# Residual stream turned token-major by DVE block transposes and a DRAM round trip, and the inter-block residual normalisation spread over later steps

A Trainium2 kernel in raw Bass, reviewed for correctness before it was run.

## The reference

~~~python
import jax, jax.numpy as jnp
from jax import lax
import numpy as np
D_MODEL = 1024
BATCH = 1
SEQ = 512
DEPTH = 1
HEAD_DIM = 64
N_HEADS = 8
N_KV_HEADS = 2
GROUP = N_HEADS // N_KV_HEADS
WINDOW = 128
BLOCK = 128
ATTN_SCALE = HEAD_DIM ** -0.5
ATTN_WIDTH = N_HEADS * HEAD_DIM
KV_WIDTH = N_KV_HEADS * HEAD_DIM
CONV_GROUPS = 8
CONV_WIDTH = CONV_GROUPS * 64
CONV_K = 3
IN_WIDTH = ATTN_WIDTH + 2 * KV_WIDTH + 3 * CONV_WIDTH + 2 * D_MODEL
D_FF = 2816
FFN_CONV_K = 3
NORM_EPS = 1e-5
def rms_norm(x, g):
    xf = x.astype(jnp.float32)
    y = xf * lax.rsqrt(jnp.mean(xf * xf, axis=-1, keepdims=True) + NORM_EPS)
    return (y * g.astype(jnp.float32)).astype(x.dtype)
def causal_depthwise_conv(x, w):
    k_width, ch = w.shape
    return lax.conv_general_dilated(
        x, w[:, None, :].astype(x.dtype), window_strides=(1,), padding=((k_width - 1, 0),),
        dimension_numbers=("NWC", "WIO", "NWC"), feature_group_count=ch)
def sliding_window_attention(q, k, v, sinks):
    b, s, _ = q.shape
    nb = s // BLOCK
    q = q.reshape(b, nb, BLOCK, N_KV_HEADS, GROUP, HEAD_DIM)
    k = k.reshape(b, nb, BLOCK, N_KV_HEADS, HEAD_DIM)
    v = v.reshape(b, nb, BLOCK, N_KV_HEADS, HEAD_DIM)
    def with_prev(t):
        prev = jnp.pad(t, ((0, 0), (1, 0), (0, 0), (0, 0), (0, 0)))[:, :-1]
        return jnp.concatenate([prev, t], axis=2)
    kw, vw = with_prev(k), with_prev(v)
    scores = jnp.einsum("bnqhgd,bnkhd->bnhgqk", q, kw).astype(jnp.float32) * ATTN_SCALE
    qi = jnp.arange(BLOCK)[:, None]
    kj = jnp.arange(2 * BLOCK)[None, :]
    dist = qi + BLOCK - kj
    band = (dist >= 0) & (dist < WINDOW)
    real = (jnp.arange(nb)[:, None, None] > 0) | (kj[None] >= BLOCK)
    mask = band[None] & real
    scores = jnp.where(mask[None, :, None, None], scores, -jnp.inf)
    sink = jnp.broadcast_to(sinks.astype(jnp.float32).reshape(1, 1, N_KV_HEADS, GROUP, 1, 1),
                            scores.shape[:-1] + (1,))
    probs = jax.nn.softmax(jnp.concatenate([scores, sink], axis=-1), axis=-1)[..., :-1]
    out = jnp.einsum("bnhgqk,bnkhd->bnqhgd", probs.astype(v.dtype), vw)
    return out.reshape(b, s, ATTN_WIDTH)
def first_inputs(seed: int = 0) -> dict:
    key = jax.random.key(seed)
    ks = jax.random.split(key, 16)
    f32 = jnp.float32
    def nrm(k, shape, scale):
        return jax.random.normal(k, shape, f32) * scale
    return {
        "x": nrm(ks[0], (BATCH, SEQ, D_MODEL), 1.0),
        "mix_norm": 1.0 + nrm(ks[1], (DEPTH, D_MODEL), 0.02),
        "w_in": nrm(ks[2], (DEPTH, D_MODEL, IN_WIDTH), D_MODEL ** -0.5),
        "b_in": nrm(ks[3], (DEPTH, IN_WIDTH), 0.02),
        "sinks": nrm(ks[4], (DEPTH, N_HEADS), 0.5),
        "conv_w": nrm(ks[5], (DEPTH, CONV_K, CONV_WIDTH), CONV_K ** -0.5),
        "w_attn_branch": nrm(ks[6], (DEPTH, ATTN_WIDTH, D_MODEL), ATTN_WIDTH ** -0.5),
        "w_conv_branch": nrm(ks[7], (DEPTH, CONV_WIDTH, D_MODEL), CONV_WIDTH ** -0.5),
        "w_out": nrm(ks[8], (DEPTH, D_MODEL, D_MODEL), D_MODEL ** -0.5),
        "ffn_norm": 1.0 + nrm(ks[9], (DEPTH, D_MODEL), 0.02),
        "w_up": nrm(ks[10], (DEPTH, D_MODEL, 2 * D_FF), D_MODEL ** -0.5),
        "ffn_conv_w": nrm(ks[11], (DEPTH, FFN_CONV_K, 2 * D_FF), FFN_CONV_K ** -0.5),
        "w_down": nrm(ks[12], (DEPTH, D_FF, D_MODEL), D_FF ** -0.5),
        "final_norm": 1.0 + nrm(ks[13], (D_MODEL,), 0.02),
    }
def first_block(x, mix_norm, w_in, b_in, sinks, conv_w, w_attn_branch, w_conv_branch, w_out,
              ffn_norm, w_up, ffn_conv_w, w_down, final_norm):
    h = x
    splits = np.cumsum([ATTN_WIDTH, KV_WIDTH, KV_WIDTH, CONV_WIDTH, CONV_WIDTH, CONV_WIDTH, D_MODEL])
    for l in range(DEPTH):
        xn = rms_norm(h, mix_norm[l])
        proj = jnp.einsum("bsd,dp->bsp", xn, w_in[l]) + b_in[l]
        q, k, v, cb, cc, cx, ga, gc = jnp.split(proj, splits, axis=-1)
        attn = sliding_window_attention(q, k, v, sinks[l])
        conv = cb * causal_depthwise_conv(cc * cx, conv_w[l])
        merged = (jax.nn.sigmoid(ga) * jnp.einsum("bsc,cd->bsd", attn, w_attn_branch[l])
                  + jax.nn.sigmoid(gc) * jnp.einsum("bsc,cd->bsd", conv, w_conv_branch[l]))
        h = h + jnp.einsum("bsd,de->bse", merged, w_out[l])
        hn = rms_norm(h, ffn_norm[l])
        up = causal_depthwise_conv(jnp.einsum("bsd,df->bsf", hn, w_up[l]), ffn_conv_w[l])
        gate, val = jnp.split(up, 2, axis=-1)
        h = h + jnp.einsum("bsf,fd->bsd", jax.nn.silu(gate) * val, w_down[l])
    return rms_norm(h, final_norm)
DEPTH_2 = 2
CHUNK = 64
MIX_WIDTH = D_MODEL
ATT_HEADS = 8
ATT_HEAD_DIM = 64
ATT_WIDTH = ATT_HEADS * ATT_HEAD_DIM
LEFT_CHUNKS = 8
BAND = (LEFT_CHUNKS + 1) * CHUNK
REL_CLIP = 256
RET_HEADS = 4
RET_HEAD_DIM = 128
RET_WIDTH = RET_HEADS * RET_HEAD_DIM
SPLIT_WIDTHS = (ATT_WIDTH, ATT_WIDTH, ATT_WIDTH, ATT_WIDTH,
                RET_WIDTH, RET_WIDTH, RET_WIDTH, RET_WIDTH)
IN_WIDTH_2 = sum(SPLIT_WIDTHS)
EPS = 1e-6
ROPE_BASE = 10000.0
NEG_INF = -1e30
def rms_norm_2(x, gain=None):
    xf = x.astype(jnp.float32)
    y = xf * lax.rsqrt(jnp.mean(xf * xf, axis=-1, keepdims=True) + EPS)
    if gain is not None:
        y = y * gain.astype(jnp.float32)
    return y.astype(x.dtype)
def rotary_tables(positions, dim):
    inv_freq = 1.0 / (ROPE_BASE ** jnp.linspace(0.0, 1.0, dim // 2, dtype=jnp.float32))
    ang = positions.astype(jnp.float32)[:, None] * inv_freq[None, :]
    return jnp.cos(ang), jnp.sin(ang)
def apply_rotary(t, cos, sin):
    t1, t2 = jnp.split(t, 2, axis=-1)
    c = cos[None, :, None, :]
    s = sin[None, :, None, :]
    return jnp.concatenate([t1 * c - t2 * s, t1 * s + t2 * c], axis=-1)
def chunked_rel_attention(q, k, v, rel_bias):
    b, s, h, dh = q.shape
    nc = s // CHUNK
    qc = q.astype(jnp.float32).reshape(b, nc, CHUNK, h, dh)
    pad = ((0, 0), (LEFT_CHUNKS * CHUNK, 0), (0, 0), (0, 0))
    kp = jnp.pad(k.astype(jnp.float32), pad).reshape(b, nc + LEFT_CHUNKS, CHUNK, h, dh)
    vp = jnp.pad(v.astype(jnp.float32), pad).reshape(b, nc + LEFT_CHUNKS, CHUNK, h, dh)
    kb = jnp.concatenate([kp[:, j:j + nc] for j in range(LEFT_CHUNKS + 1)], axis=2)
    vb = jnp.concatenate([vp[:, j:j + nc] for j in range(LEFT_CHUNKS + 1)], axis=2)
    scores = jnp.einsum("bnqhd,bnkhd->bnhqk", qc, kb) * (dh ** -0.5)
    q_off = jnp.arange(CHUNK)[:, None] + LEFT_CHUNKS * CHUNK
    k_off = jnp.arange(BAND)[None, :]
    dist = q_off - k_off
    bias = rel_bias.astype(jnp.float32)[:, jnp.clip(dist, -REL_CLIP, REL_CLIP) + REL_CLIP]
    key_pos = (jnp.arange(nc)[:, None] - LEFT_CHUNKS) * CHUNK + k_off
    valid = (key_pos >= 0)[None, :, None, None, :]
    scores = jnp.where(valid, scores + bias[None, None], NEG_INF)
    p = jax.nn.softmax(scores, axis=-1)
    out = jnp.einsum("bnhqk,bnkhd->bnqhd", p, vb)
    return out.reshape(b, s, h * dh)
def chunkwise_retention(q, k, v, cos, sin):
    b, s, h, dk = q.shape
    dv = v.shape[-1]
    nc = s // CHUNK
    q = apply_rotary(q.astype(jnp.float32), cos, sin)
    k = apply_rotary(k.astype(jnp.float32), cos, sin) * (dk ** -0.5)
    v = v.astype(jnp.float32)
    log_g = jnp.log1p(-jnp.exp2(-5.0 - jnp.arange(h, dtype=jnp.float32)))
    idx = jnp.arange(CHUNK, dtype=jnp.float32)
    intra_decay = jnp.exp(jnp.abs(idx[:, None] - idx[None, :])[None] * log_g[:, None, None])
    k_decay = jnp.exp((CHUNK - 1 - idx)[None, :] * log_g[:, None])
    q_decay = jnp.exp((idx + 1.0)[None, :] * log_g[:, None])
    chunk_decay = jnp.exp(CHUNK * log_g)
    qc = q.reshape(b, nc, CHUNK, h, dk)
    kc = k.reshape(b, nc, CHUNK, h, dk)
    vc = v.reshape(b, nc, CHUNK, h, dv)
    att = jnp.einsum("bnihd,bnjhd->bnhij", qc, kc) * intra_decay[None, None]
    o_intra = jnp.einsum("bnhij,bnjhe->bnihe", att, vc)
    kv = jnp.einsum("bnjhd,hj,bnjhe->bnhde", kc, k_decay, vc)
    def step(state, kv_n):
        return state * chunk_decay[None, :, None, None] + kv_n, state
    _, states = lax.scan(step, jnp.zeros((b, h, dk, dv), jnp.float32), jnp.moveaxis(kv, 1, 0))
    states = jnp.moveaxis(states, 0, 1)
    o_inter = jnp.einsum("bnihd,hi,bnhde->bnihe", qc, q_decay, states)
    o = rms_norm_2(o_intra + o_inter)
    return o.reshape(b, s, h * dv)
def hybrid_layer(x, norm_gain, w_in, w_out, rel_bias, cos, sin):
    b, s, _ = x.shape
    hn = rms_norm_2(x, norm_gain)
    proj = hn @ w_in.astype(hn.dtype)
    cuts = list(np.cumsum(SPLIT_WIDTHS)[:-1])
    aq, ak, av, ag, rq, rk, rv, rg = jnp.split(proj, cuts, axis=-1)
    ya = chunked_rel_attention(aq.reshape(b, s, ATT_HEADS, ATT_HEAD_DIM),
                               ak.reshape(b, s, ATT_HEADS, ATT_HEAD_DIM),
                               av.reshape(b, s, ATT_HEADS, ATT_HEAD_DIM), rel_bias)
    yr = chunkwise_retention(rq.reshape(b, s, RET_HEADS, RET_HEAD_DIM),
                             rk.reshape(b, s, RET_HEADS, RET_HEAD_DIM),
                             rv.reshape(b, s, RET_HEADS, RET_HEAD_DIM), cos, sin)
    y = jnp.concatenate([ya * jax.nn.silu(ag.astype(jnp.float32)),
                         yr * jax.nn.silu(rg.astype(jnp.float32))], axis=-1).astype(x.dtype)
    return x + y @ w_out.astype(x.dtype)
def second_inputs(seed: int = 0) -> dict:
    key = jax.random.key(seed)
    kx, kg, ki, ko, kb, kf = jax.random.split(key, 6)
    x = jax.random.normal(kx, (BATCH, SEQ, D_MODEL), jnp.float32)
    positions = jnp.arange(SEQ, dtype=jnp.int32)
    norm_gain = 1.0 + 0.02 * jax.random.normal(kg, (DEPTH_2, D_MODEL), jnp.float32)
    w_in = jax.random.normal(ki, (DEPTH_2, D_MODEL, IN_WIDTH_2), jnp.float32) * D_MODEL ** -0.5
    w_out = jax.random.normal(ko, (DEPTH_2, MIX_WIDTH, D_MODEL), jnp.float32) * MIX_WIDTH ** -0.5
    rel_bias = 0.1 * jax.random.normal(kb, (DEPTH_2, ATT_HEADS, 2 * REL_CLIP + 1), jnp.float32)
    final_gain = 1.0 + 0.02 * jax.random.normal(kf, (D_MODEL,), jnp.float32)
    return {"x": x, "positions": positions, "norm_gain": norm_gain, "w_in": w_in,
            "w_out": w_out, "rel_bias": rel_bias, "final_gain": final_gain}
def second_block(x, positions, norm_gain, w_in, w_out, rel_bias, final_gain):
    cos, sin = rotary_tables(positions, RET_HEAD_DIM)
    for layer in range(DEPTH_2):
        x = hybrid_layer(x, norm_gain[layer], w_in[layer], w_out[layer], rel_bias[layer], cos, sin)
    return rms_norm_2(x, final_gain)
def setup_inputs(seed=0):
    out = dict(first_inputs(seed))
    for name, value in second_inputs(seed + 1).items():
        if name != "x":
            out[name + "_2"] = value
    return out
def reference(
    x, mix_norm, w_in, b_in, sinks, conv_w, w_attn_branch, w_conv_branch, w_out, ffn_norm, w_up,
    ffn_conv_w, w_down, final_norm, positions_2, norm_gain_2, w_in_2, w_out_2, rel_bias_2,
    final_gain_2,
):
    x = first_block(
        x, mix_norm, w_in, b_in, sinks, conv_w, w_attn_branch, w_conv_branch, w_out, ffn_norm,
        w_up, ffn_conv_w, w_down, final_norm,
    )
    return second_block(
        x, positions_2, norm_gain_2, w_in_2, w_out_2, rel_bias_2, final_gain_2,
    )
_drawn_inputs = setup_inputs
def setup_inputs(seed=0):
    import zlib
    import numpy as np
    out = dict(_drawn_inputs(seed))
    spreads = {}
    factors = {'sinks': 7.599, 'ffn_norm': 2.922, 'rel_bias_2': 8.0, 'final_gain_2': 2.867}
    for name, (base, spread) in spreads.items():
        noise = np.random.default_rng([zlib.crc32(name.encode()), seed]).standard_normal(out[name].shape)
        drawn = base * np.exp(spread * noise) if base else spread * noise
        out[name] = __import__('jax').numpy.asarray(drawn.astype(out[name].dtype))
    for name, factor in factors.items():
        out[name] = (out[name] * factor).astype(out[name].dtype)
    return out
~~~

## The kernel before

This version passed the check below.

Parts that the change does not touch are left out, as marked.

~~~python
import numpy as np
import concourse.bass as bass
from concourse import mybir
from contextlib import ExitStack
def block_then_hybrid_layers(
    nc, x, mix_norm, w_in, b_in, sinks, conv_w, w_attn_branch, w_conv_branch, w_out, ffn_norm, w_up,
    ffn_conv_w, w_down, final_norm, positions_2, norm_gain_2, w_in_2, w_out_2, rel_rev, final_gain_2,
    const_a, const_d, out,
):
    F32 = mybir.dt.float32
    F32R = mybir.dt.float32r
    I32 = mybir.dt.int32
    ALU = mybir.AluOpType
    ACT = mybir.ActivationFunctionType
    class Counter:
        def __init__(self, sem):
            self.sem, self.n = sem, 0
    class Line(Counter):
        def __init__(self, sem):
            super().__init__(sem)
            self.items, self.past = [], {}
        def put(self, ins, after, done, step):
# ... lines 23 to 32 left out
        def play(self, e):
            for waits, ins, done, step in self.items:
                for sem, val in waits:
                    e.wait_ge(sem, val)
                i = ins(e)
                if done is not None:
                    i.then_inc(done.sem, step)
    def flat(toks):
        if toks is None:
# ... lines 42 to 48 left out
    with ctx:
        sem = lambda n: ctx.enter_context(nc.semaphore(n))
        PE, DV, AC, PO, SP = (Line(sem("s_" + n)) for n in ("pe", "dve", "act", "pool", "sp"))
# ... lines 52 to 60 left out
        NRAW, NW = 3, 4
        RAW = sb("raw", NRAW * 1024)
        WHI = sb("whi", NW * 1024, F32R)
        WLO = sb("wlo", NW * 1024, F32R)
        H = sb("h", 4096)
# ... lines 66 to 69 left out
        XTM = at("xtm", 4096, x1_off)
        RB = sb("rb", 512)
        CA = sb("ca", 200)
        ones_off = top[0]
        ONESR = sb("ones", 128, F32R)
        FOLD = at("fold", 128, ones_off)
        COLS = sb("cols", 288)
        STAT = sb("stat", 272)
        SMX = sb("smx", 64)
        ROT = sb("rot", 1024)
        DEC = sb("dec", 2048)
        TMP = sb("tmp", 3072)
# ... lines 82 to 88 left out
        XMH, XML, PA, PTA, ZC, ROWS, RX, MASK = pool_plan("a_", [
# ... lines 90 to 92 left out
        _, UB, CB = pool_plan("f_", [("sums", 2048, F32), ("u", 4 * 514, F32), ("c", 4 * 512, F32)])
# ... lines 94 to 97 left out
        SUMS = at("sums", 1024, pool_off)
        SQ = at("sq", 1024, pool_off + 4 * 1024)
        NRM = at("nrm", 96, pool_off + 4 * 4096)
        RB2 = at("rb2", 512, x1_off + 4 * (4096 + 5 * 512))
        RC = at("rc", 512, x1_off + 4 * (4096 + 6 * 512))
        RS = at("rs", 512, x1_off + 4 * (4096 + 7 * 512))
        GAIN = at("gain", 1024, x0_off)
        OUTB = at("outb", 4096, x0_off + 4 * 4096)
        DIAG = at("diag", 1024, pool_off + 4 * 4608, F32R)
        YB = at("yb", 512, pool_off - 4 * 512)
        PS = [ctx.enter_context(nc.psum_tensor(f"ps{i}", [128, 512], F32)) for i in range(8)]
        bank_free = {i: [] for i in range(8)}
        def claim(bank):
            free, bank_free[bank] = bank_free[bank], None
            assert free is not None, bank
            return free
        ONES = ONESR[:, :].bitcast(F32)
        IDENT = CA[:, 0:128]
        MASKN = MASK[:, :]
        INVF = CA[:, 128:129]
        SGN = CA[:, 129:130]
        TWOPI = CA[:, 130:131]
        AHEAD = CA[:, 131:195]
        TURN = [part * 2.0 ** (-12 * i - 12) for i, part in enumerate((0x28B, 0xE60, 0xDB9, 0x391, 0x054))]
        def f32(ap):
            return ap.bitcast(F32)
        def act(o, i, func=ACT.Copy, scale=1.0, bias=None, accum=None, after=()):
# ... lines 125 to 130 left out
        def tt(o, a, b, op, after=(), on=DV):
            return on.put(lambda e: e.tensor_tensor(o, a, b, op), after, on, 1)
        def stt(o, a, s, b, op0, op1, after=()):
            return DV.put(lambda e: e.scalar_tensor_tensor(o, a, s, b, op0, op1), after, DV, 1)
        def ts(o, a, s1, s2, op0, op1=None, after=(), on=DV):
            if op1 is None:
                return on.put(lambda e: e.tensor_scalar(o, a, s1, None, op0), after, on, 1)
# ... lines 138 to 140 left out
        def ttr(o, a, b, op0, op1, init, accum, after=()):
            return DV.put(lambda e: e.tensor_tensor_reduce(o, a, b, 1.0, init, op0, op1, accum), after, DV, 1)
        def blocks(o, i, after=()):
            return DV.put(lambda e: e.transpose(o, i), after, DV, 1)
        def add_up(o, i, after=()):
            return DV.put(lambda e: e.tensor_reduce(o, i, mybir.AxisListType.X, ALU.add), after, DV, 1)
        def memset(o, v, after=(), on=PO):
            return on.put(lambda e: e.memset(o, v), after, on, 1)
        def mm(o, l, r, start, stop, after=(), mark=False):
            return PE.put(lambda e: e.matmul(o, l, r, start=start, stop=stop), after, PE if mark else None, 1)
        def tr(o, i, ident, after=(), mark=False):
            return PE.put(lambda e: e.transpose(o, i, ident), after, PE if mark else None, 1)
        def dma(o, i, done, after=()):
            return SP.put(lambda e: e.dma_start(o, i), after, done, 16)
        agenda, step_no, n_prod = {}, [0], [0]
# ... lines 156 to 169 left out
        def at_once(work):
            for _ in work:
                pass
        def halves_later(hi, lo, src, after, free=()):
            th = act(hi, src, after=[after, free])
            yield 1
# ... lines 176 to 237 left out
        W = Stream()
# ... lines 239 to 265 left out
        T = Slots([TMP[:, 512 * i:512 * i + 512] for i in range(5)])
        def tiles(a):
            return a.rearrange("p (t c) -> p t c", c=128)
        def rsqrt_of(src, n, scale, eps, after, on=DV, c=None):
            c = cols(3 * n) if c is None else c
            v, y, a = c[:, 0:n], c[:, n:2 * n], c[:, 2 * n:3 * n]
# ... lines 272 to 287 left out
        def make_diag(r, after):
# ... lines 289 to 291 left out
            t = tt(rl, r, rh, ALU.subtract, after=t)
            for i, part in enumerate((rh, rl)):
                d = tiles(DIAG[:, 512 * i:512 * i + 512])
                t = tt(d, IDENT.unsqueeze(1).broadcast_to([128, 4, 128]), part.unsqueeze(2).broadcast_to([128, 4, 128]),
                       ALU.mult, after=[t, diag_free])
            return t
        def spread_rows(dst, tdiag, bank, free=()):
            mm(PS[bank][:, :], ONESR[:, :], DIAG[:, 0:512], True, False, after=[tdiag, t_ones, claim(bank)])
            tp = mm(PS[bank][:, :], ONESR[:, :], DIAG[:, 512:1024], False, True, mark=True)
            diag_free[:] = [tp]
            ta = act(dst, PS[bank][:, :], after=[tp, free])
            bank_free[bank] = [ta]
            return ta
        def token_sums(n, bank):
            turned = blocks(SQ[:, 0:512 * n], SUMS[:, 0:512 * n], after=[sums_tok[i] for i in range(n)])
            part = SUMS[:, 0:16 * n]
            t = add_up(part, SQ[:, 0:512 * n].rearrange("p (j b) -> p j b", b=32), after=turned)
            yield
            o = PS[bank][:, 0:16 * n]
            yield o, mm(o, FOLD[:, :], part, True, True, after=[t, va["fold"], claim(bank)], mark=True)
        def spread(dst, r, after):
            return blocks(dst.rearrange("p (j b) -> p j b", b=32), r.unsqueeze(2).broadcast_to([128, 16, 32]), after)
        def by_token(r, after):
            o = cols(4)
            for i in range(4):
                t = act(o[32 * i:32 * i + 32, :], r[32 * i:32 * i + 32, i::4], after=after)
            return o, t
        d_x = [Counter(sem(f"s_x{t}")) for t in range(4)]
        d_c = Counter(sem("s_c"))
        d_id = Counter(sem("s_id"))
        d_mix = Counter(sem("s_mix"))
        d_rows = Counter(sem("s_rows"))
        d_snk = Counter(sem("s_snk"))
        d_pos = Counter(sem("s_pos"))
        d_dec = Counter(sem("s_dec"))
        d_m = [Counter(sem(f"s_m{i}")) for i in range(2)]
        d_gain = Counter(sem("s_gain"))
        d_px = [Counter(sem(f"s_px{i}")) for i in range(2)]
        d_po = Counter(sem("s_po"))
        d_out = Counter(sem("s_out"))
        win, wab, wcb, wo, wup, wdn = w_in[0], w_attn_branch[0], w_conv_branch[0], w_out[0], w_up[0], w_down[0]
        for m in [4, 5, 0, 1, 2, 3]:
            plan_fm(win, m)
        for j in range(4):
            for m in (14 + j, 10 + j, 6 + j):
                plan_fm(win, m, on_pool=m % 2 == 0)
        for m in range(9):
            if m < 8:
                plan_fm(win, 18 + m)
                plan_fm(win, 26 + m)
            if m:
                c = slice(128 * (m - 1), 128 * m)
                plan.append(([(0, 4, kview(wab)[:, :, c]), (4, 8, kview(wcb)[:, :, c])], 8, 128, False))
        for m in range(8):
            plan_fm(wo, m)
        PARTS = [(0, 6), (6, 14), (14, 22)]
# ... lines 348 to 399 left out
        MIX = lambda k: COLS[:, k:k + 1]
        BCOL = lambda m: COLS[:, 8 + m:9 + m]
        FFN = lambda k: COLS[:, 42 + k:43 + k]
        FIN = lambda k: COLS[:, 50 + k:51 + k]
        NG2 = lambda k: COLS[:, 66 + k:67 + k]
        CONV = lambda k, j: COLS[:, 74 + 4 * k + j:75 + 4 * k + j]
        QB = lambda j: COLS[:, 218 + j:219 + j]
        HB = lambda j: COLS[:, 222 + j:223 + j]
        FG = lambda k: COLS[:, 238 + k:239 + k]
        SINK, NSINK = COLS[:, 264:272], COLS[:, 272:280]
# ... lines 410 to 479 left out
        def proj(evac):
# ... lines 481 to 483 left out
            begin(W.split())
        def first_tiles(evacs, between, done=(), wait=0):
            toks = list(done)
            for i, work in enumerate(between):
# ... lines 488 to 492 left out
            for (b, t), ev in zip(toks, evacs):
                if wait:
                    later(wait, ev(b, t))
                else:
                    begin(ev(b, t))
# ... lines 498 to 501 left out
        QS = [X1H[:, 512 * h:512 * h + 512] for h in range(8)]
        KH = [X1L[:, 512 * g:512 * g + 512] for g in range(2)]
        KL = [X1L[:, 1024 + 512 * g:1536 + 512 * g] for g in range(2)]
        VV = X1L[:, 2048:3072].rearrange("p (g b c) -> p g b c", g=2, c=128)
# ... lines 506 to 717 left out
        def rotary_turns():
            R_ = [DEC[:, 0:512], DEC[:, 512:1024], DEC[:, 1024:1536], ROT[:, 512:1024],
# ... lines 720 to 796 left out
        def add_square(i, m, scale, after):
            s = SUMS[:, 512 * i:512 * i + 512]
            q = SQ[:, 512 * i:512 * i + 512]
            if m == 0:
                sums_tok[i] = act(s, Hk(m), ACT.Square, scale=scale, after=after)
                return sums_tok[i]
            tq = act(q, Hk(m), ACT.Square, scale=scale, after=[after, sq_free[i]])
            sums_tok[i] = tt(s, s, q, ALU.add, after=[tq, sums_tok[i]], on=PO)
            sq_free[i] = [sums_tok[i]]
            return tq
        def new_h(m, bank, tok, gain, scales):
            h_tok[m] = stt(Hk(m), PS[bank][:, :], 0.5, Hk(m), ALU.mult, ALU.add, after=[tok, h_tok[m]])
            bank_free[bank] = [h_tok[m]]
            if gain is None:
                return
            if m < 7:
                yield 1
            X0.th[m] = act(X0.hi[:, m, :], Hk(m), scale=gain(m), after=[h_tok[m], tok])
            h_read[m] = [X0.th[m]]
            for i, s in enumerate(scales):
                h_read[m].append(add_square(i, m, 1.0 if s is None else s(m), h_tok[m]))
            yield 1
            X0.tl[m] = stt(X0.lo[:, m, :], Hk(m), gain(m), f32(X0.hi[:, m, :]), ALU.mult, ALU.subtract,
                           after=X0.th[m])
            h_read[m].append(X0.tl[m])
        def out_tiles(nk, late, gain, scales, group):
            ws = [W.take() for _ in range(group)]
            bs = [banks.next() for _ in range(group)]
            for m, (w, b) in enumerate(zip(ws, bs)):
                product(w, b, X1.ks(0, nk - late), True, False, by_k=m == 0)
            for m in range(8):
                if m < group:
                    w, b = ws[m], bs[m]
                    tok = product(w, b, X1.ks(nk - late, nk, nk - late), False, True, last=True)
                else:
                    w, b = W.take(), banks.next()
                    tok = product(w, b, X1.ks(0, nk), True, True, last=True, by_k=m == 0)
                begin(new_h(m, b, tok, gain, scales))
                begin(W.split())
        out_tiles(8, 0, FFN, [None], 0)
        def norm_steps(eps, n=1, wait=1, rb2_free=None):
            st = {}
            def go():
                sums = token_sums(n, 7)
                next(sums)
                yield wait
                o, tok = next(sums)
                r, t = rsqrt_of(o, 16 * n, 1.0 / 1024, eps, tok, c=NRM[:, 0:48 * n])
                bank_free[7] = [t]
                rb["rb"] = spread(RB[:, :], r[:, 16 * n - 16:16 * n], [t, rb["rb"]])
                if eps != 1e-5 or n == 2:
                    st["r"] = by_token(r[:, 16 * n - 16:16 * n], t)
                if n == 2:
                    t2 = spread(RB2[:, :], r[:, 0:16], t)
                    for k in range(8):
                        t = tt(Hk(k), Hk(k), RB2[:, :], ALU.mult, after=[t2, h_read[k]], on=PO)
                        h_tok[k] = ts(Hk(k), Hk(k), FIN(k), None, ALU.mult, after=t, on=PO)
                    rb2_free.append(t)
            return st, [lambda: begin(go()), lambda: None]
        ub = Slots([UB[:, 514 * i:514 * i + 514] for i in range(4)])
        cb = Slots([CB[:, 512 * i:512 * i + 512] for i in range(4)])
        t_upad = [memset(u[:, 0:2], 0.0, after=h_tok[7]) for u in ub.aps]
        ff = {}
        down_done = [[]]
        def evac_up(f, slot):
            def go(bank, tok):
                ku, u, fu = ub.take()
                a = tt(u[:, 2:514], PS[bank][:, :], RB[:, :], ALU.mult, after=[tok, rb["rb"], fu])
                bank_free[bank] = [a]
                yield 1
                kc, c, fc = cb.take()
                tc = yield from conv_taps(c, u, [FCONV(i, f) for i in range(3)], [a, t_upad], fc)
                ub.free[ku] = tc
                if f < 22:
# ... lines 871 to 873 left out
                    yield 1
                    t2 = stt(c, th, 1.0, c, ALU.add, ALU.mult, after=[t1, tc])
                    T.free[kt] = [t2]
                    ff[f] = (kc, c, t2)
                else:
                    while f - 22 not in ff:
# ... lines 880 to 887 left out
            return go
        for pi, (a, b) in enumerate(PARTS):
            evs = []
            for j in range(a, b):
                evs += [evac_up(j, j - a), evac_up(22 + j, j - a)]
            if pi == 0:
                first_tiles(evs[:2], norm_steps(1e-5)[1])
                evs = evs[2:]
                rot["dec"] = dma(DEC[:, :], const_d, d_dec, after=rot["turns"])
            for ev in evs:
                proj(ev)
            lastp = pi == 2
            out_tiles(b - a, 1, FG if lastp else None, [None, FIN] if lastp else [], 3)
            down_done[0] = [W.done[W.n_take - 1]]
            if pi == 1:
                rotary_sines()
        sets = [SETS[:, 0:3072], SETS[:, 3072:6144]]
        qk_free = [[], []]
        s2s = Slots([S2[:, 0:512], S2[:, 512:1024]])
        p_bufs, p_free = [PB[:, 0:1280], PB[:, 1280:2560], PX[:, :]], [[], [], []]
        hps, pxs, rps = Slots(p_bufs, [0], p_free), Slots(p_bufs, [2, 1], p_free), Slots(p_bufs, [0, 1], p_free)
        ptbs = Slots([PTB[:, :]])
        ybs = Slots([YB[:, :]])
        ms = Slots([MB[:, :], MB2[:, :]])
        PO_T = [0, 128, 384, 768]
        PT_K = [0, 512, 1024, 896]
        AT_K = [0, 4, 7, 9]
        pd_free, spot_free = [[]], [[], []]
        SPOT = [nc.dram_tensor(f"turned_{i}", (128, 1280), F32).ap() for i in range(2)]
        def layer_b(l):
            nonlocal banks
            tok_k, tok_q, tok_v, tok_s2, bias_of = {}, {}, {}, {}, {}
            X1.th.clear()
            X1.tl.clear()
            slot_free, q_read, v_read = {s: [] for s in range(4, 8)}, {}, {}
            banks = Banks([0, 1, 2])
            def load_bias(i):
                k, o, free = ms.take()
                src = bass.AP(tensor=rel_rev.tensor, offset=rel_rev.offset + (8 * l + i) * 640, ap=[[1, 128], [1, 512]])
                t = dma(o, src, d_m[k], after=free)
                a = ts(o[:, 0:448], o[:, 0:448], -1.0, None, ALU.mult, after=t, on=PO)
                bias_of[i] = k, o, [a, tt(o[:, 448:512], AHEAD, o[:, 448:512], ALU.subtract, after=[t, t_c], on=PO)]
            ms.free[1] = [ms.free[1], W.done[W.n_take - 1]]
            load_bias(0)
            load_bias(1)
            st, steps = norm_steps(1e-5, 2, 3, slot_free[5]) if l == 0 else norm_steps(1e-6)
            def views(s):
                z = sets[s % 2]
                f = lambda a, n: z[:, a:a + n]
                if s < 4:
                    return {"kh": [f(0, 512), f(512, 512)], "kl": [f(1024, 512), f(1536, 512)],
                            "q": [f(2048, 512), f(2560, 512)]}
                return {"kh": f(0, 512), "kl": f(512, 512), "qh": f(1024, 512), "ql": f(1536, 512)}
            def v_at(j, t):
                if j == 3:
                    z = SETS[:, 0:6144].rearrange("p (s c) -> p s c", c=3072)
                    return z[:, :, 2048 + 256 * t:2304 + 256 * t]
                z = X1H[:, 2048:4096] if j == 1 else SETS[:, 6144:8192]
                return z[:, 512 * t:512 * t + 512].rearrange("p (s c) -> p s c", c=256)
            def ev_k(s):
                def go(bank, tok):
# ... lines 949 to 954 left out
            def ev_q(s):
                def go(bank, tok):
                    k, t, free = T.take()
                    a = stt(backwards(t), tiles(PS[bank][:, :]), -0.125, tiles(RB[:, :]), ALU.mult, ALU.mult,
                            after=[tok, rb["rb"], free])
                    bank_free[bank] = [a]
                    yield 1
                    tok_q[s] = yield from stack_q(views(s)["q"], t, None, a, qk_free[s % 2])
                    T.free[k] = tok_q[s]
                return go
            def project_v(j):
                ws, bs = [W.take() for _ in range(2)], [banks.next() for _ in range(2)]
                free = [[], (), [v_read.get(s) for s in (0, 1)], [q_read.get(s) for s in (2, 3)]][j]
                r, tr_ = st["r"]
                def evac(bank, ts_, tok):
                    n, parts = 64 if j < 2 else 128, []
                    for t in ts_:
                        src, v = PS[bank][:, 256 * (t % 2):256 * (t % 2) + 256], v_at(j, t)
                        if j < 2:
                            v = v.rearrange("p s (e c) -> p (s e) c", c=128)
# ... lines 975 to 1034 left out
            def head(i, rest=1):
# ... lines 1036 to 1100 left out
                yield 1
                o, free = PS[7], claim(7)
                by_q = lambda a, x0, x1: a.rearrange("p (q x) -> p q x", q=4)[:, :, 32 * x0:32 * x1]
                for kt in range(4):
                    vk = v_at(s // 2, kt)[:, s % 2, 128 * e:128 * e + 128]
                    x0, x1 = AT_K[kt], AT_K[kt] + 4 - kt
                    mm(by_q(o[:, :], kt, 4), vk, by_q(hi, x0, x1), kt == 0, False, after=[tok_v[s // 2], th, free])
                    tp = mm(by_q(o[:, :], kt, 4), vk, by_q(lo, x0, x1), False, kt == 3, after=tl, mark=kt == 3)
                ptbs.free[0] = [tp]
                if e == 1:
                    v_read[s] = [tp]
                    if s in (2, 3):
                        for free in slot_free.values():
                            free.append(tp)
                yield 1
# ... lines 1116 to 1122 left out
                    yfree = y_half[s]
                q4 = lambda a: a.rearrange("p (q t c) -> p q t c", q=4, t=4)
                y = YB[r, :].rearrange("p (t q c) -> p q t c", q=4, t=4)[:, ::-1, :, ::-1]
                t2 = tt(y, q4(o[r, :]), q4(t[r, :]), ALU.add, after=[t1, yfree])
                bank_free[7] = [t2]
                T.free[k] = [t2]
                if e == 1:
                    k3, s2, ts2 = tok_s2[s]
                    k, t, free = T.take()
                    t3 = tt(t, YB[:, :], s2, ALU.mult, after=[t2, ts2, free])
                    ybs.free[0] = [t3]
                    s2s.free[k3] = [t3]
                    yield 1
                    X1.th[s], X1.tl[s] = yield from halves_later(X1.hi[:, s, :], X1.lo[:, s, :], t, t3)
                    T.free[k] = [X1.th[s], X1.tl[s]]
            def a_step_later(work):
                yield 1
                yield from work
            y_half, rk_tok, rq_tok = {}, {}, {}
            def ret(i):
                s = 4 + i
                v = views(s)
                def score(kt, bank, c0, free):
                    n = 512 - 128 * kt
                    o = PS[bank][:, c0:c0 + n]
                    kk, q = slice(128 * kt, 128 * kt + 128), slice(128 * kt, 512)
                    mm(o, v["kh"][:, kk], v["qh"][:, q], True, False, after=[rk_tok[s], rq_tok[s], free])
                    mm(o, v["kh"][:, kk], v["ql"][:, q], False, False)
                    return o, mm(o, v["kl"][:, kk], v["qh"][:, q], False, True, mark=True)
                def decay(kt, o, tp):
                    a0, n = PT_K[kt], 512 - 128 * kt
                    return tt(pb[:, a0:a0 + n], o, DEC[:, 512 * i:512 * i + n], ALU.mult, after=[tp, rot["dec"], pfree])
                o0, tp0 = score(0, 3, 0, claim(3))
                free = claim(4)
                o1, _ = score(1, 4, 0, free)
                o3, tp3 = score(3, 4, 384, free)
                yield 1
                kp, pb, pfree = rps.take()
                t0 = decay(0, o0, tp0)
                bank_free[3] = [t0]
                t1 = decay(1, o1, tp3)
                t3 = decay(3, o3, tp3)
                bank_free[4] = [t3]
                o2, tp2 = score(2, 5, 0, claim(5))
                yield 1
                _, pt, tfree = ptbs.take()
                hi, lo = pt[:, 0:1280], pt[:, 1280:2560]
                t2 = decay(2, o2, tp2)
                bank_free[5] = [t2]
                th = [act(hi[:, 0:512], pb[:, 0:512], after=[t0, tfree]),
                      act(hi[:, 512:1024], pb[:, 512:1024], after=[t3, tfree])]
                yield 1
                th.append(act(hi[:, 1024:1280], pb[:, 1024:1280], after=[t2, tfree]))
                tl = [tt(lo[:, a:b], pb[:, a:b], f32(hi[:, a:b]), ALU.subtract, after=[th[j], tfree])
                      for j, (a, b) in enumerate(((0, 512), (512, 1024)))]
                yield 1
                tl.append(tt(lo[:, 1024:1280], pb[:, 1024:1280], f32(hi[:, 1024:1280]), ALU.subtract, after=[th[2], tfree]))
# ... lines 1180 to 1192 left out
                both = [part(PS[3 + h][:, :]) for h in range(2)]
                ob = [tiles(pb[:, 256 * h:256 * h + 256]) for h in range(2)]
                tmp = [tiles(pb[:, 512 + 256 * h:768 + 256 * h]) for h in range(2)]
                t1 = [act(tmp[h], both[h][:, :, 128:256], after=[ends[2 * h + 1], th, tl]) for h in range(2)]
                yield 1
                t2 = [tt(ob[h], both[h][:, :, 0:128], tmp[h], ALU.add, after=[t1[h], tl]) for h in range(2)]
                bank_free[3], bank_free[4] = [t2[0]], [t2[1]]
                yield 1
                sc = cols(4)
                for t in range(4):
                    t3 = act(tmp[t // 2][:, t % 2, :], ob[t // 2][:, t % 2, :], ACT.Square, accum=sc[:, t:t + 1],
                             after=t2[t // 2])
                rr, t4 = rsqrt_of(sc, 4, 1.0 / 128, 1e-6, t3, on=PO)
                yield 3
                t5 = [act(ob[t // 2][:, t % 2, :], ob[t // 2][:, t % 2, :], scale=rr[:, t:t + 1], after=t4)
                      for t in range(4)]
                yield 1
                free = claim(7)
                for t in range(4):
                    tp = tr(PS[7][:, 128 * t:128 * t + 128], ob[t // 2][:, t % 2, :], IDENT, after=[t5[t], free], mark=t == 3)
                rps.free[kp] = [tp]
                yield 1
                while s not in tok_s2:
                    yield 1
                k3, s2, ts2 = tok_s2[s]
                k, t, free = T.take()
                t3 = tt(t, PS[7][:, :], s2, ALU.mult, after=[tp, ts2, free])
                bank_free[7] = [t3]
                s2s.free[k3] = [t3]
                yield 1
                X1.th[s], X1.tl[s] = yield from halves_later(X1.hi[:, s, :], X1.lo[:, s, :], t, t3,
                                                             slot_free[s])
                T.free[k] = [X1.th[s], X1.tl[s]]
            def h_turn(k):
                free = claim(6)
                for t in range(4):
                    tp = tr(PS[6][:, 128 * t:128 * t + 128], H[:, 512 * k + 128 * t:512 * k + 128 * t + 128], IDENT,
                            after=[h_tok[k], free], mark=t == 3)
                yield 1
                h_tok[k] = act(Hk(k), PS[6][:, :], after=[tp, h_read[k]])
                bank_free[6] = [h_tok[k]]
            start = step_no[0]
            at_step = lambda n, work: agenda.setdefault(start + n, []).append(work)
            at_step(13 - l, head(0, 1))
            for i in range(1, 8):
                at_step(13 - l + 6 * i if i == 0 else 12 + 6 * i, head(i))
            evs = []
            for s in range(4):
                evs += [ev_k(s), ev_q(s)] + [s // 2] * (s % 2 == 0) + [ev_g(s)]
            for s in range(4, 8):
                evs += [ev_r(s, "kh", "kl", rk_tok), ev_r(s, "qh", "ql", rq_tok)]
                evs += [[2], [3], [ev_g(4)], [ev_g(5), ev_g(6), ev_g(7)]][s - 4]
            for i, n in enumerate((66, 74, 82, 91)):
                at_step(n - 1, a_step_later(ret(i)))
            if l == 1:
                for k, n in enumerate((64, 66, 68, 74, 76, 78, 80, 85)):
                    at_step(n, h_turn(k))
            n_prod[0] = 0
            banks = Banks([0, 1, 2, 5])
            first_tiles(evs[:2], steps)
            for n, ev in enumerate(evs[2:]):
                if n == 1:
                    banks = Banks([0, 1, 2])
                    a1 = tt(RC[:, :], ROT[:, 0:512], RB[:, :], ALU.mult, after=[rb["rb"], rot["tok"]], on=PO)
                    rc_tok[0] = [a1, tt(RS[:, :], ROT[:, 512:1024], RB[:, :], ALU.mult, after=[rb["rb"]], on=PO)]
                if isinstance(ev, int):
                    project_v(ev)
                else:
                    proj(ev)
            return tok_s2
        layer_b(0)
        banks = Banks([0, 1, 2, 6])
        out_tiles(8, 1, lambda m: NG2(m), [None], 4)
        tok_s2 = layer_b(1)
        t_gain = dma(GAIN[:, :], bass.AP(tensor=final_gain_2.tensor, offset=final_gain_2.offset,
                                         ap=[[0, 128], [1, 1024]]), d_gain, after=[W.done[W.n_take - 1]])
        ob = OUTB[:, :].rearrange("p (t c) -> p t c", c=1024)
        hv = H[:, :].rearrange("p (k t c) -> p k t c", k=8, c=128)
        so = cols(4)
        o_tok = {}
        def out_half(t, bank, tok):
            o = ob[:, t, 0:512]
            a = stt(tiles(o), tiles(PS[bank][:, :]), 0.5, hv[:, 0:4, t, :], ALU.mult, ALU.add,
                    after=[tok, list(h_tok.values())])
            kq, q, fq = T.take()
            b = act(q, o, ACT.Square, accum=so[:, t:t + 1], after=[a, fq])
            T.free[kq] = [b]
            bank_free[bank] = [a]
            o_tok[t] = b
        def out_mm(bank, t, k, kk, w, start, stop, mark, a=0, b=512):
            i, wh, wl = w
            xh, xl = X1.hi[:, k, 128 * t:128 * t + 128], X1.lo[:, k, 128 * t:128 * t + 128]
            mm(PS[bank][:, 0:b - a], xh, wh[:, kk, a:b], start, False, after=[W.hi[i], X1.th[k], claim(bank) if start else ()])
            hook()
            mm(PS[bank][:, 0:b - a], xh, wl[:, kk, a:b], False, False, after=[W.lo[i]])
            hook()
            tok = mm(PS[bank][:, 0:b - a], xl, wh[:, kk, a:b], False, stop, after=[X1.tl[k]], mark=mark)
            hook()
            return tok
        b0 = [0, 1, 2, 6]
        for kb in range(4):
            w = W.take()
            for kk in range(2):
                k = 2 * kb + kk
                for t in range(4):
                    tok = out_mm(b0[t], t, k, kk, w, k == 0, k == 7, k == 7 or (kk == 1 and t == 3))
                    if k == 7:
                        out_half(t, b0[t], tok)
            W.done[w[0]] = tok
            begin(W.split())
        ws = [W.take() for _ in range(4)]
        def out_part(t, a, b, bank):
            c0, n = 512, b - a
            for k in range(8):
                tok = out_mm(bank, t, k, k % 2, ws[k // 2], k == 0, k == 7, k == 7, a - c0, b - c0)
            o = ob[:, t, a:b]
            x_ = stt(tiles(o), tiles(PS[bank][:, 0:n]), 0.5, hv[:, a // 128:b // 128, t, :], ALU.mult, ALU.add, after=tok)
            bank_free[bank] = [x_]
            sq = cols(1)
            kq, q, fq = T.take()
            y = ttr(q[:, 0:n], o, o, ALU.mult, ALU.add, 0.0, sq, after=[x_, fq])
            T.free[kq] = [y]
            return sq, y
        o = ob[:, 3, 0:512]
        tg = [tt(o, o, GAIN[:, 0:512], ALU.mult, after=[o_tok[3], t_gain], on=PO)]
        for t in range(4):
            parts = [(512, 1024)] if t < 3 else [(512, 768), (768, 1024)]
            sm = cols(1)
            tsm = ts(sm, so[:, t:t + 1], 1.0 / 1024, 1e-6, ALU.mult, ALU.add, after=o_tok[t])
            for i, (a, b) in enumerate(parts):
                sq, y = out_part(t, a, b, (3 + t + i) % 8)
                if b < 1024:
                    s2 = cols(1)
                    tsm = stt(s2, sq, 1.0 / 1024, sm, ALU.mult, ALU.add, after=[tsm, y])
                    sm = s2
                    o = ob[:, t, a:b]
# ... lines 1329 to 1331 left out
            tr_ = act(r, sq, ACT.Sqrt, scale=1.0 / 1024, bias=sm, after=[tsm, y])
            tv = stt(v, sq, 1.0 / 1024, sm, ALU.mult, ALU.add, after=[tsm, y])
            tr_ = DV.put(lambda e, r=r: e.reciprocal(r, r), tr_, DV, 1)
            tr_ = tt(a, r, r, ALU.mult, after=tr_)
            tr_ = stt(a, a, -0.5, v, ALU.mult, ALU.mult, after=[tr_, tv])
            tr_ = stt(r, a, 1.5, r, ALU.add, ALU.mult, after=tr_)
            if t < 3:
                for a in (0, 512):
                    o = ob[:, t, a:a + 512]
                    tf = stt(o, o, r, GAIN[:, a:a + 512], ALU.mult, ALU.mult, after=[tr_, t_gain])
                t_done = dma(out[0][128 * t:128 * t + 128, :], ob[:, t, :], d_out, after=tf)
            else:
                tf = act(ob[:, t, 0:512], ob[:, t, 0:512], scale=r, after=[tr_, tg])
                t_done = dma(out[0][128 * t:128 * t + 128, 0:512], ob[:, t, 0:512], d_out, after=tf)
                o = ob[:, t, 512:768]
                tf = ts(o, o, r, None, ALU.mult, after=[tr_, tg])
                o = ob[:, t, 768:1024]
                tf = stt(o, o, r, GAIN[:, 768:1024], ALU.mult, ALU.mult, after=[tr_, t_gain])
                t_done = dma(out[0][128 * t:128 * t + 128, 512:1024], ob[:, t, 512:1024], d_out, after=tf)
        assert W.n_take == len(plan) and not agenda
        with nc.Block() as block:
            @block.sync
            def _(e):
                SP.play(e)
                e.wait_ge(t_done[0].sem, t_done[1])
            @block.scalar
            def _(e):
# ... lines 1359 to 1368 left out
_INS = ["x", "mix_norm", "w_in", "b_in", "sinks", "conv_w", "w_attn_branch", "w_conv_branch", "w_out", "ffn_norm",
        "w_up", "ffn_conv_w", "w_down", "final_norm", "positions_2", "norm_gain_2", "w_in_2", "w_out_2",
        "rel_bias_2", "final_gain_2"]
def _constants():
# ... lines 1373 to 1378 left out
    a[:, 384] = np.tile(freq, 2)
# ... lines 1380 to 1386 left out
def kernel(**inputs):
# ... lines 1388 to 1391 left out
    def give(name, a):
        arrays[f"in_{name}_dram"] = a
        args.append(nc.dram_tensor(f"in_{name}_dram", a.shape, mybir.dt.from_np(a.dtype), kind="ExternalInput").ap())
# ... lines 1395 to 1403 left out
    args.append(nc.dram_tensor("out_0_dram", (1, 512, 1024), mybir.dt.float32, kind="ExternalOutput").ap())
# ... lines 1405 to 1408 left out
~~~

## The change

The final output stage needs the residual H with tokens on partitions. The change replaces 32 PE transposes through PSUM bank 6 by one DVE 32x32 block transpose per 128-feature tile, a store to a DRAM scratch tensor, and four loads that put the blocks on their token partitions. This takes work off TensorE and ScalarE. It also moves the Pool multiplications that finish the first block's norm on H from the start of the first hybrid layer to steps 49 to 70.

~~~diff
--- before.py
+++ after.py
@@ -327,8 +327,10 @@
         d_m = [Counter(sem(f"s_m{i}")) for i in range(2)]
         d_gain = Counter(sem("s_gain"))
         d_px = [Counter(sem(f"s_px{i}")) for i in range(2)]
         d_po = Counter(sem("s_po"))
+        d_ht = [Counter(sem(f"s_ht{i}")) for i in range(2)]
+        d_hb = Counter(sem("s_hb"))
         d_out = Counter(sem("s_out"))
         win, wab, wcb, wo, wup, wdn = w_in[0], w_attn_branch[0], w_conv_branch[0], w_out[0], w_up[0], w_down[0]
         for m in [4, 5, 0, 1, 2, 3]:
             plan_fm(win, m)
@@ -833,9 +835,9 @@
                     tok = product(w, b, X1.ks(0, nk), True, True, last=True, by_k=m == 0)
                 begin(new_h(m, b, tok, gain, scales))
                 begin(W.split())
         out_tiles(8, 0, FFN, [None], 0)
-        def norm_steps(eps, n=1, wait=1, rb2_free=None):
+        def norm_steps(eps, n=1, wait=1):
             st = {}
             def go():
                 sums = token_sums(n, 7)
                 next(sums)
@@ -846,13 +848,9 @@
                 rb["rb"] = spread(RB[:, :], r[:, 16 * n - 16:16 * n], [t, rb["rb"]])
                 if eps != 1e-5 or n == 2:
                     st["r"] = by_token(r[:, 16 * n - 16:16 * n], t)
                 if n == 2:
-                    t2 = spread(RB2[:, :], r[:, 0:16], t)
-                    for k in range(8):
-                        t = tt(Hk(k), Hk(k), RB2[:, :], ALU.mult, after=[t2, h_read[k]], on=PO)
-                        h_tok[k] = ts(Hk(k), Hk(k), FIN(k), None, ALU.mult, after=t, on=PO)
-                    rb2_free.append(t)
+                    rb["rb2"] = spread(RB2[:, :], r[:, 0:16], t)
             return st, [lambda: begin(go()), lambda: None]
         ub = Slots([UB[:, 514 * i:514 * i + 514] for i in range(4)])
         cb = Slots([CB[:, 512 * i:512 * i + 512] for i in range(4)])
         t_upad = [memset(u[:, 0:2], 0.0, after=h_tok[7]) for u in ub.aps]
@@ -911,8 +909,10 @@
         ms = Slots([MB[:, :], MB2[:, :]])
         PO_T = [0, 128, 384, 768]
         PT_K = [0, 512, 1024, 896]
         AT_K = [0, 4, 7, 9]
+        turn_free, h_back_tok = [[], []], []
+        HT = nc.dram_tensor("h_turned", (1024, 512), F32).ap()
         pd_free, spot_free = [[]], [[], []]
         SPOT = [nc.dram_tensor(f"turned_{i}", (128, 1280), F32).ap() for i in range(2)]
         def layer_b(l):
             nonlocal banks
@@ -929,9 +929,9 @@
                 bias_of[i] = k, o, [a, tt(o[:, 448:512], AHEAD, o[:, 448:512], ALU.subtract, after=[t, t_c], on=PO)]
             ms.free[1] = [ms.free[1], W.done[W.n_take - 1]]
             load_bias(0)
             load_bias(1)
-            st, steps = norm_steps(1e-5, 2, 3, slot_free[5]) if l == 0 else norm_steps(1e-6)
+            st, steps = norm_steps(1e-5, 2, 3) if l == 0 else norm_steps(1e-6)
             def views(s):
                 z = sets[s % 2]
                 f = lambda a, n: z[:, a:a + n]
                 if s < 4:
@@ -1134,8 +1134,13 @@
                     s2s.free[k3] = [t3]
                     yield 1
                     X1.th[s], X1.tl[s] = yield from halves_later(X1.hi[:, s, :], X1.lo[:, s, :], t, t3)
                     T.free[k] = [X1.th[s], X1.tl[s]]
+            def h_final(k):
+                t = tt(Hk(k), Hk(k), RB2[:, :], ALU.mult, after=[rb["rb2"], h_read[k]], on=PO)
+                h_tok[k] = ts(Hk(k), Hk(k), FIN(k), None, ALU.mult, after=t, on=PO)
+                slot_free[5].append(t)
+                yield
             def a_step_later(work):
                 yield 1
                 yield from work
             y_half, rk_tok, rq_tok = {}, {}, {}
@@ -1223,15 +1228,19 @@
                 X1.th[s], X1.tl[s] = yield from halves_later(X1.hi[:, s, :], X1.lo[:, s, :], t, t3,
                                                              slot_free[s])
                 T.free[k] = [X1.th[s], X1.tl[s]]
             def h_turn(k):
-                free = claim(6)
-                for t in range(4):
-                    tp = tr(PS[6][:, 128 * t:128 * t + 128], H[:, 512 * k + 128 * t:512 * k + 128 * t + 128], IDENT,
-                            after=[h_tok[k], free], mark=t == 3)
-                yield 1
-                h_tok[k] = act(Hk(k), PS[6][:, :], after=[tp, h_read[k]])
-                bank_free[6] = [h_tok[k]]
+                pd = PD[:, 512 * (k % 2):512 * (k % 2) + 512]
+                t = blocks(pd.rearrange("p (i t c) -> p i t c", i=4, t=4),
+                           Hk(k).rearrange("p (t i c) -> p i t c", t=4, i=4), after=[h_tok[k], pd_free[0], turn_free[k % 2]])
+                turn_free[k % 2] = [dma(HT[128 * k:128 * k + 128, :], pd, d_ht[k % 2], after=t)]
+                h_read[k].append(t)
+                yield
+            def h_back(i):
+                src = HT.rearrange("(x j) (i c) -> i j x c", x=32, i=4)[i]
+                h_back_tok.append(dma(H[32 * i:32 * i + 32, :].rearrange("p (x c) -> p x c", c=128), src, d_hb,
+                                      after=[turn_free, [h_read[k] for k in range(8)]]))
+                yield
             start = step_no[0]
             at_step = lambda n, work: agenda.setdefault(start + n, []).append(work)
             at_step(13 - l, head(0, 1))
             for i in range(1, 8):
@@ -1243,11 +1252,16 @@
                 evs += [ev_r(s, "kh", "kl", rk_tok), ev_r(s, "qh", "ql", rq_tok)]
                 evs += [[2], [3], [ev_g(4)], [ev_g(5), ev_g(6), ev_g(7)]][s - 4]
             for i, n in enumerate((66, 74, 82, 91)):
                 at_step(n - 1, a_step_later(ret(i)))
-            if l == 1:
-                for k, n in enumerate((64, 66, 68, 74, 76, 78, 80, 85)):
-                    at_step(n, h_turn(k))
+            if l == 0:
+                for k in range(8):
+                    at_step(49 + 3 * k, h_final(k))
+            else:
+                for k in range(8):
+                    at_step(63 + 2 * k, h_turn(k))
+                for i in range(4):
+                    at_step(81 + 2 * i, h_back(i))
             n_prod[0] = 0
             banks = Banks([0, 1, 2, 5])
             first_tiles(evs[:2], steps)
             for n, ev in enumerate(evs[2:]):
@@ -1266,15 +1280,15 @@
         tok_s2 = layer_b(1)
         t_gain = dma(GAIN[:, :], bass.AP(tensor=final_gain_2.tensor, offset=final_gain_2.offset,
                                          ap=[[0, 128], [1, 1024]]), d_gain, after=[W.done[W.n_take - 1]])
         ob = OUTB[:, :].rearrange("p (t c) -> p t c", c=1024)
-        hv = H[:, :].rearrange("p (k t c) -> p k t c", k=8, c=128)
+        hv = H[:, :].rearrange("p (x t c) -> p x t c", t=4, c=32)
+        small = lambda a: a.rearrange("p (x c) -> p x c", c=32)
         so = cols(4)
         o_tok = {}
         def out_half(t, bank, tok):
             o = ob[:, t, 0:512]
-            a = stt(tiles(o), tiles(PS[bank][:, :]), 0.5, hv[:, 0:4, t, :], ALU.mult, ALU.add,
-                    after=[tok, list(h_tok.values())])
+            a = stt(small(o), small(PS[bank][:, :]), 0.5, hv[:, 0:16, t, :], ALU.mult, ALU.add, after=[tok, h_back_tok])
             kq, q, fq = T.take()
             b = act(q, o, ACT.Square, accum=so[:, t:t + 1], after=[a, fq])
             T.free[kq] = [b]
             bank_free[bank] = [a]
@@ -1305,9 +1319,9 @@
             c0, n = 512, b - a
             for k in range(8):
                 tok = out_mm(bank, t, k, k % 2, ws[k // 2], k == 0, k == 7, k == 7, a - c0, b - c0)
             o = ob[:, t, a:b]
-            x_ = stt(tiles(o), tiles(PS[bank][:, 0:n]), 0.5, hv[:, a // 128:b // 128, t, :], ALU.mult, ALU.add, after=tok)
+            x_ = stt(small(o), small(PS[bank][:, 0:n]), 0.5, hv[:, a // 32:b // 32, t, :], ALU.mult, ALU.add, after=tok)
             bank_free[bank] = [x_]
             sq = cols(1)
             kq, q, fq = T.take()
             y = ttr(q[:, 0:n], o, o, ALU.mult, ALU.add, 0.0, sq, after=[x_, fq])
~~~

## The check

The check is the build for the chip, then a run in the instruction-level simulator with its race detector on. The run must end, and the outputs must be finite and agree with the reference within bounds. The ways it can end:

A. it passes
B. a data race: two accesses to the same memory (SBUF, PSUM or DRAM) that nothing orders, a PSUM bank conflict among them
C. a semaphore race: a wait that different increments can meet, or an increment or clear that is not ordered with a wait and can change what the wait sees
D. deadlock or hang: instructions wait on each other for ever, whether the build finds the cycle, the simulator stops, or the run times out
E. NaN or inf turns up in an output or on the way
F. wrong values: finite, but they differ from the reference by more than the check allows
G. a read of memory that was never written or still holds another tile's data, or an access out of bounds
H. the build refuses the kernel: no space, an operand or instruction that the hardware rules do not allow, or a check of the builder such as low-precision accumulation
I. the chip stops the program with an error

## The review, before the run

**Layout of the turned H.** `Hk(k)` holds feature 128k+32g+a on partition 32g+a and token 128t+32i+c in column 128t+32i+c. The input view `"p (t i c) -> p i t c"` and output view `"p (i t c) -> p i t c"` both walk 32-wide blocks in (i, t) order. A 32x32 transpose therefore leaves `pd[32g+j, 128i+32t+a]` = token 128t+32i+j, feature 128k+32g+a.

The store puts that in HT row 128k+32g+j, which is 32x+j with x = 4k+g. `"(x j) (i c) -> i j x c"` at `[i]` reads [j, x, c] into `H[32*i:32*i+32, :]`, column 128x+32t+a. The reader's `"p (x t c) -> p x t c"` then gives token 128t+p, feature 32x+c. Both slices, `hv[:, 0:16, t, :]` and `hv[:, a // 32:b // 32, t, :]`, match `small(...)` in shape: 16 blocks for 512 columns, 8 for 256. Only one operand is in PSUM.

**DRAM scratch HT.** `h_back` waits on `turn_free`, the last token of each `d_ht`. Turns run at steps 63 to 77 and loads at 81 to 87, so all eight stores are already listed. Each `d_ht[i]` carries four stores. Store k+2 follows a transpose that waited for store k, so no two are in flight on one semaphore and a wait for 64 covers all four.

**H overwritten by DMA.** Each load writes all 4096 columns of 32 partitions. It waits on `h_read[k]` for all k, which holds the ScalarE and DVE reads from `new_h` and now the block transpose through `h_read[k].append(t)`. The transpose itself waits on `h_tok[k]`.

**Readers of the new H.** `out_half` waits on `[tok, h_back_tok]`. It is emitted in the last round of the output loop, well after step 87, so the list holds four tokens. The four loads share `d_hb`. A single wait for 64 is unambiguous. Separate waits for 16, 32 and 48 would not be, and the merging code in `put` is not shown. `out_part` needs no wait of its own, because DVE has already passed that one.

**PD shared with the heads.** This place deserves the least trust. `h_turn` waits on `pd_free[0]`, but a head that wrote PD later would not wait on the turn's DMA. Head 7 starts at step 12+42 = 54. `ret(0)` takes PTB at step 68, so head 7's last product must be emitted by then, and its PD transpose and DMA round trip come several steps earlier. That puts the PD write near 58 to 62, before 63. PD must also hold 1024 columns, and the 1280-column `SPOT` suggests it does. Neither line is shown.

**RB2 kept longer.** RB2 occupies X1 low slot 5. Its readers now run up to step 70. The only later writer is `ret(1)`, which starts at step 74 and passes `slot_free[s]` many steps after that. Every `h_final` has appended its Pool token to `slot_free[5]` by then. RC and RS sit in slots 6 and 7. Heads write their outputs only to slots 0 to 3.

**H in layer 0.** No instruction needs the normalised H before `out_tiles(8, 1, ...)`, where `new_h` waits on `h_tok[m]`, set by `h_final`. `rb["rb2"]` is set in the first steps, well before 49.

**PSUM bank 6.** The turn no longer claims it. The output stage claims it with the tokens of its last user.

**Deadlock.** Every wait names an instruction already put, so emission order is a valid order across all the queues, SP included.

**Build.** `blocks` was already used with three-dimensional views, and four-dimensional views already go to DVE in `y`. The bare `yield` needs `begin` to take None as the end, which is likely but not shown.

**Numerics.** The transpose and the copies move fp32 unchanged. The norm products are the same operations, only later.

Chances: A 0.80, B 0.08, C 0.03, D 0.01, E 0.01, F 0.02, G 0.01, H 0.03, I 0.01.

Forecast: A

## The result

The version passed the check. It also gave the right result on a Trainium2 chip.

## Why

The run shows that the version holds, in the simulator and on a chip. Why each place holds is read from the code; no variant with a part left out was run.

**Layout.** `blocks` transposes each 32 by 32 piece, and the two views of `h_turn` keep the pieces in (i, t) order. For tile k, group g and lane j, column 128i+32t+a of `pd` holds token 128t+32i+j of feature 128k+32g+a.

The store puts this in row 32x+j of `HT`, with x = 4k+g. `"(x j) (i c) -> i j x c"` then sends it to partition 32i+j, column 128x+32t+a. The reader `"p (x t c) -> p x t c"` finds token 128t+p, feature 32x+c.

Swapping i and t in one view only would give finite but wrong values (not run).

**Store before load in DRAM.** `h_back` waits on `turn_free`, read when the load is put. The turns are put at steps 63 to 77 and the loads at 81 to 87, so the list holds the last store of each parity. Each transpose also waits for the store two turns earlier, because `turn_free[k % 2]` is in its `after`. The last two stores therefore stand for all eight.

A load put before step 77 would have missed turn 7. It could then have read rows not yet stored and overwritten H under a transpose (not run).

**H written in place by DMA.** `h_read` covers the ScalarE and VectorE reads left by `new_h`. The transposes are covered twice, by `h_read[k].append(t)` and by `turn_free`, since each store waits on its transpose.

**New H before its readers.** `out_half` waits on `[tok, h_back_tok]`. `out_part` has no such wait, but its `stt` runs on the same engine after those of `out_half`, so it inherits the order. Leaving `h_back_tok` out would have left the later reads of H without a wait on the loads' own counter (not run).

**Four loads on one counter.** All four loads use `d_hb`, and their only shown reader takes all four tokens. Having seen the full 64, it cannot be misled by a partial count. A wait for 16 meant for the first load could be met by parts of several.

**RB2.** It lies in slot 5 of X1's low half. Its readers are put at steps 49 to 70, and each adds its token to `slot_free[5]`. `ret(1)` starts at step 74 and passes `slot_free[s]` to `halves_later` many steps later. The append hands `halves_later` the Pool reads to wait on. It may not be the sole order: the values that `ret(1)` writes also depend on `rr`, from `rsqrt_of` with `on=PO`, which is put on Pool after all these readers (a version without the append was not run).

**H in the first hybrid layer.** The delayed multiplications set `h_tok[k]`, and `new_h` waits on `h_tok[m]` before adding to H.

**What stays open.** How heads use PD is in lines left out. The turn waits on `pd_free[0]`, but no shown line makes a head that writes PD later wait on the turn's store. The pass shows that no such conflict was caught, not which order prevents it. How `put` merges several tokens of one counter is also not shown.

## On a chip

A simulator pass leaves open how DMA completions interleave in real time, which matters here for a store and a reload through `HT` and for four loads on `d_hb`. The Trainium skill's page "DMA: Bandwidth & Descriptors" says that only the full semaphore count shows that the data has landed and that the queue alone gives no order; by the code as printed, the waits on `turn_free` and `h_back_tok` ask for that. The result reports a right answer on a Trainium2 chip but not how many runs it covers.

## The review in hindsight

The forecast of A was right. The deciding steps were the index trace, "column 128x+32t+a", followed through transpose, store, load and reader, and the step count for the round trip, "Turns run at steps 63 to 77 and loads at 81 to 87".

The weakest step was PD. The estimate "near 58 to 62" was inferred from the step at which head 7 starts and from when `ret(0)` takes PTB. The lines that would confirm it are left out, and the review said so. The pass agrees with the conclusion but does not confirm those numbers.

One point could have been sharper. The review credited `h_read[k].append(t)` with ordering the loads after the transposes, but `turn_free` already does so, since each store waits on its transpose. The append is a second guard, not the only one.

## What to carry to other kernels

When a transpose is replaced by block moves and a trip through DRAM, follow one element by index through every view down to the reader's slice. Where wait lists are filled while the program is being emitted, check that each list is complete at the point where it is read, by comparing the steps of the producers with that of the consumer. When several DMAs in flight share one semaphore, the reader should wait for the full total, because a smaller count does not say which transfer has landed.
